# A change to a kernel

A Trainium2 kernel in raw Bass for eight cores. Each change is traced through the code before it is run; then its result is given, and at the end why.

## The inputs

From the reference program:

~~~python
D_MODEL = 1024
BATCH = 1
SEQ = 1024
DEPTH = 2
N_MIXERS = 4
HEAD_DIM = 64
N_HEADS = D_MODEL // HEAD_DIM
D_FF = 4 * D_MODEL
Q_BLOCK = 128
ROPE_THETA = 500000.0
ROT_DIM = HEAD_DIM // 4
RMS_EPS = 1e-6
NEG_INF = -1e30
FORCE_SCORE = 1e9
POOL_WINDOWS = (2, 4, 8, 16)
POOL_GROUP = D_MODEL // len(POOL_WINDOWS)
CONV_WIDTH = 3
NSA_KV_HEADS = 4
NSA_GROUP = N_HEADS // NSA_KV_HEADS
CMP_BLOCK = 32
CMP_STRIDE = 16
SLC_BLOCK = 64
SLC_TOPK = 16
WIN = 512
CMP_HIDDEN = 256
kernel_name = "hybrid_fox_pool_conv_nsa_trunk"
~~~

The reference program's inputs, by name, type and shape, before any split over the cores:

~~~text
x: float32 [1, 1024, 1024]
positions: int32 [1024]
l0_norm_mix: float32 [1024]
l0_fox_w_qkv: float32 [1024, 3072]
l0_fox_w_f: float32 [1024, 16]
l0_fox_b_f: float32 [16]
l0_fox_w_o: float32 [1024, 1024]
l0_norm_mlp: float32 [1024]
l0_mlp_w1: float32 [1024, 4096]
l0_mlp_w2: float32 [4096, 1024]
l1_norm_mix: float32 [1024]
l1_pool_w: float32 [4, 256, 256]
l1_pool_scale: float32 [1024]
l1_norm_mlp: float32 [1024]
l1_mlp_w1: float32 [1024, 4096]
l1_mlp_w2: float32 [4096, 1024]
l2_norm_mix: float32 [1024]
l2_conv_w_in: float32 [1024, 3072]
l2_conv_w: float32 [3, 1024]
l2_conv_w_out: float32 [1024, 1024]
l2_norm_mlp: float32 [1024]
l2_mlp_w1: float32 [1024, 4096]
l2_mlp_w2: float32 [4096, 1024]
l3_norm_mix: float32 [1024]
l3_nsa_w_in: float32 [1024, 2608]
l3_nsa_cmp_pe_k: float32 [32, 64]
l3_nsa_cmp_w1_k: float32 [2048, 256]
l3_nsa_cmp_w2_k: float32 [256, 64]
l3_nsa_cmp_pe_v: float32 [32, 64]
l3_nsa_cmp_w1_v: float32 [2048, 256]
l3_nsa_cmp_w2_v: float32 [256, 64]
l3_nsa_w_o: float32 [1024, 1024]
l3_norm_mlp: float32 [1024]
l3_mlp_w1: float32 [1024, 4096]
l3_mlp_w2: float32 [4096, 1024]
final_norm: float32 [1024]
~~~

## The kernel

This version passes the check below. Parts that the changes do not touch are left out, as marked.

~~~python
from contextlib import ExitStack
import numpy as np
import concourse.bass as bass
from concourse import mybir
F32 = mybir.dt.float32
F32R = mybir.dt.float32r
ACT = mybir.ActivationFunctionType
ALU = mybir.AluOpType
CORES = 8
T = 1024
D = 1024
P = 128
KD = D // P
HEADS = 16
HD = 64
PAIRS = HEADS // 2
FF = 4096
NF = FF // P
WINDOWS = (2, 4, 8, 16)
HALO = max(WINDOWS)
OWN = T // CORES
QN = OWN + HALO
Q2 = 2 * QN
FIRST_Q = T - QN
NT = T // P
HALF = 512
VQ = 256
VG = VQ + HEADS
V0_ORDER = (4, 5, 6, 7, 0, 1, 2, 3)
X_PIECES = [(0, HALF, HALF + 2 * P), (0, HALF + 2 * P, T), (0, 0, HALF)] + [(k, 0, T) for k in range(1, KD)]
FIRST_PIECES = len(X_PIECES) - KD + 1
SCALE = HD ** -0.5
EPS = 1e-6
NEG = -1e30
KB = 1024
ARENA = 206 * KB
RING_A, RING_B = 4, 16
SQ_BUFS = 3
SPLIT_AHEAD = 14
STAT_AT = 14
O_EARLY = 2
O_AHEAD = 5
O_LAST = 4
GROUP = HALF // P
GROUPS = NF // GROUP
FIRST_GROUPS = 3
KPAIRS = KD // 2
POOL_AT = 6
POOL_EARLY = 1
POOL_BEFORE_STAT = 2
WINDOWS_AHEAD = 5
FIRST_LIMIT = 8
FIRST_AHEAD = 2
UP1_AHEAD = 15
TAIL_AHEAD = 8
def unit_order():
    order = [("k", 0), ("q", 0)]
    for p in range(PAIRS - 1):
        order += [("q", p + 1), ("k", p + 1)]
        if p in (2, 4):
            order += [("v", p // 2, 0), ("v", p // 2, 1)]
    order += [("v", 3, 0), ("v", 3, 1)]
    order += [("o", j) for j in range(KD)]
# ... lines 64 to 76 left out
UNITS = unit_order()
U = {name: n for n, name in enumerate(UNITS)}
FIRST_B = U["o", 0]
UP1_ORDER = [name for name in UNITS if name[0] == "up1"]
def build(nc, weights, w_vg, x_t, x_own, b_f, gains, pool_scale, key_cols, mask, tri_in, ident_in, band_in, band_halo_in,
          gain_out, out):
    ctx = ExitStack()
    with ctx:
        def sem(name):
            return ctx.enter_context(nc.semaphore(name))
        base = (nc.sbuf_base + 31) // 32 * 32
        ctx.enter_context(nc.sbuf_tensor("arena", [P, ARENA // 4], F32))
        def at(name, shape, dt, off):
            return nc.alloc_sbuf_tensor_at(name, shape, dt, offset=base + off)
        ident = at("ident", [P, P], F32, 0)
# ... lines 92 to 102 left out
        pool_rstd = at("pool_rstd", [P, 2], F32, 6784)
        band_halo = at("window_band_halo", [HALO, len(WINDOWS) * HALO], F32, 6848)
        xr = at("residual", [P, KD * QN], F32, 7 * KB)
        sq_r = at("residual_squares", [P, KD * QN], F32, 7 * KB + 4608)
        GT = NT * HEADS
# ... lines 108 to 111 left out
        XG = 16 * KB
        xg = at("x_gain_parts", [P, 2 * KD * T], F32R, XG)
        VK = 80 * KB
# ... lines 115 to 120 left out
        RA = 112 * KB
        LP = 144 * KB
# ... lines 123 to 131 left out
        OT = 180 * KB
        o_t = at("attn_out_parts", [P, PAIRS * Q2], F32R, OT)
        HT = 189 * KB
        q_hi = [at(f"q_hi{i}", [P, Q2], F32R, HT + 1152 * i) for i in range(2)]
        q_lo = [at(f"q_lo{i}", [P, Q2], F32R, HT + 2304 + 1152 * i) for i in range(2)]
        SC = HT + 4608
# ... lines 138 to 141 left out
        row_inv = at("row_inv", [P, QN], F32, SC + 7488)
        o_f32 = at("attn_out_f32", [P, QN], F32, SC + 8064)
        q_half = at("q_half", [P, QN], F32, SC + 8640)
        q_f32 = at("q_f32", [P, QN], F32, SC + 9216)
        diag = at("rstd_diagonals", [P, 2 * P], F32, SC)
        h_t = at("h_parts", [P, KD * Q2], F32R, HT)
        g_t = at("pool_in_parts", [P, KD * Q2], F32R, OT)
        hid = at("hidden_parts", [P, NF * Q2], F32R, LP)
        z_hi, z_lo = (at(n, [P, D], F32R, HT + 4 * KB * i) for i, n in enumerate(("pool_z_hi", "pool_z_lo")))
        m_t = at("mlp1_in_parts", [P, KD * 2 * OWN], F32R, LP)
        band_hi, band_lo = (at(n, [P, len(WINDOWS) * OWN], F32R, LP + 8 * KB + 2 * KB * i) for i, n in enumerate(
            ("window_band_hi", "window_band_lo")))
        band_halo_hi, band_halo_lo = (at(n, [HALO, len(WINDOWS) * HALO], F32R, LP + 12 * KB + 256 * i) for i, n in enumerate(
            ("window_band_halo_hi", "window_band_halo_lo")))
        hid1 = [at(f"hidden_parts_1_{i}", [P, GROUP * 2 * OWN], F32R, LP + 18 * KB + 4 * KB * i) for i in range(3)]
        gain_row = at("gain_row", [P, D], F32, LP + 32 * KB)
        hid_nat = [at(f"hidden_nat{i}", [P, HALF], F32, OT + 2 * KB * i) for i in range(3)]
        x_nat = at("x_nat", [P, D], F32, HT)
        y_nat = at("y_nat", [P, D], F32, HT + 4 * KB)
        S2 = 198 * KB
        half_sb = [at(f"half_sb{i}", [P, 2 * QN], F32, S2 + 1152 * i) for i in range(2)]
        act_sb = [at(f"act_sb{i}", [P, 2 * QN], F32, S2 + 2304 + 1152 * i) for i in range(3)]
        both_sb = at("down_halves", [P, 2 * QN], F32, S2)
        z_halo = [[at(f"pool_z_halo{g}_{part}", [HALO, 2 * P], F32R, off) for part, off in enumerate(offs)] for g, offs in enumerate(
            ((S2 + 1152, S2 + 2176), (S2 + 3200, S2 + 4224), (S2 + 6400, HT + 8 * KB), (1536, 2560)))]
        y_sq = at("y_squares", [P, HALF], F32, S2)
        st_row = at("rstd_own_row", [P, QN], F32, S2 + 5760)
        st_ms = at("own_mean_square", [P, QN], F32, 1536)
        def ring_slot(n, off):
            return (at(f"w_raw{n}", [P, 1024], F32, off), at(f"w_lo{n}", [P, 1024], F32R, off),
                    at(f"w_hi{n}", [P, 1024], F32R, off + 4 * KB))
        ring_a = [ring_slot(f"a{i}", RA + 8 * KB * i) for i in range(RING_A)]
        a_places = [RA + 8 * KB * ((FIRST_B + i + RING_A - 1) % RING_A) for i in range(RING_A)]
        b_places = a_places[0:2] + [VK + 24 * KB, VK + 16 * KB] + a_places[2:4] + [XG + 8 * KB * i for i in range(8)]
        b_places += [VK, VK + 8 * KB]
        ring_b = [ring_slot(f"b{i}", off) for i, off in enumerate(b_places)]
        def slot_of(u):
            return ring_a[(u + RING_A - 1) % RING_A] if u < FIRST_B else ring_b[(u - FIRST_B) % RING_B]
        ps = ctx.enter_context(nc.psum_tensor("acc", [P, 8 * HALF], F32))
        def bank(b, n=HALF):
            return ps[:, b * HALF:b * HALF + n]
# ... lines 183 to 203 left out
        max_step, max_done, sub_done, exp_done = sem("max_step"), sem("max_done"), sem("sub_done"), sem("exp_done")
        p_hi_done, p_lo_done = sem("p_hi_done"), sem("p_lo_done")
        sum_step, sum_full, sum_packed, inv_done = sem("sum_step"), sem("sum_full"), sem("sum_packed"), sem("inv_done")
        pv_full, o_done, o_hi_done, o_lo_done = sem("pv_full"), sem("o_done"), sem("o_hi_done"), sem("o_lo_done")
        o_full, dn0_full, z_full = sem("o_full"), sem("dn0_full"), sem("z_full")
        x1_step, x2_step, x3_done = sem("x1_step"), sem("x2_step"), sem("x3_done")
        h_hi, h_lo, g_hi, g_lo, m_hi, m_lo = (sem(n) for n in ("h_hi", "h_lo", "g_hi", "g_lo", "m_hi", "m_lo"))
        sq1_step, sq2_done, sq2_added, sq3_done = (sem(n) for n in ("sq1_step", "sq2_done", "sq2_added", "sq3_done"))
        o_stat, dn0_stat, pool_stat = sem("o_stat"), sem("dn0_stat"), sem("pool_stat")
        inv1_step, inv3_step = sem("inv1_step"), sem("inv3_step")
        up_full, up_half, up_sum, up_relu, up_sq, hid_hi, hid_lo = (sem(n) for n in (
            "up_full", "up_half", "up_sum", "up_relu", "up_sq", "hid_hi", "hid_lo"))
        z_hi_done, z_lo_done, band_hi_done, band_lo_done, pooled = (sem(n) for n in (
            "z_hi_done", "z_lo_done", "band_hi_done", "band_lo_done", "pooled"))
        nat_full, nat_done = sem("nat_full"), sem("nat_done")
        relu1, sq1, turned, hid1_hi, hid1_lo = (sem(n) for n in ("relu1", "relu1_squared", "turned", "hid1_hi", "hid1_lo"))
        dn_full, y_sum, ss_done, fin_step, fin_rt = (sem(n) for n in ("dn_full", "y_sum", "ss_done", "fin_step", "fin_rt"))
        y_gain, y_done = sem("y_gain"), [sem(f"y_done{i}") for i in range(2)]
        y_out = [sem(f"y_out{i}") for i in range(2)]
        block = ctx.enter_context(nc.Block())
        proj = [("v", 0, t) for t in V0_ORDER] + [("k", 0, 0), ("q", 0), ("k", 0, 1)]
        for p in range(PAIRS - 1):
            proj += [("k", p + 1, 0), ("q", p + 1), ("k", p + 1, 1)]
            if p in (2, 4):
                proj += [("v", p // 2, t) for t in range(NT)]
        proj += [("v", 3, t) for t in range(NT)]
        PROJ = {name: n for n, name in enumerate(proj)}
        K1_BANK = 3
        LAST_V_BANKS = (4, 5, 0, 1, 2, 3, 4, 5)
# ... lines 233 to 240 left out
        def proj_bank(n):
            return proj_banks[n]
        PV_BANKS = [6] * (PAIRS - 1) + [4]
        O_BANKS, DN0_BANKS = tuple(range(KD)), (6, 7)
        O_STAT_BANK, DN0_STAT_BANKS, POOL_STAT_BANK = 7, (4, 5), 5
        def z_psum(g):
            return bank(g)[:, 0:2 * P], bank(g)[0:HALO, 2 * P:4 * P]
        def pooled_psum(j):
            return bank(4 + j % 4, P)
        BAND_HALVES = [slice(i * 2 * OWN, (i + 1) * 2 * OWN) for i in range(2)]
        SS = VG + 16
        def xr_cols(j, first=0):
            return slice(j * QN + first, (j + 1) * QN)
        def tokens3(a, n, j0, j1, c0, c1):
            return a[:, :].rearrange("p (k n) -> p k n", n=n)[:, j0:j1, c0:c1]
        def up_banks(i):
            v = ps[:, 2 * (i % 3) * HALF:(2 * (i % 3) + 2) * HALF].rearrange("p (b n) -> p b n", n=HALF)
            return v[:, :, 0:QN], v[:, :, QN:Q2]
# ... lines 259 to 268 left out
            if what == "dn0":
                parts = NF // KD - 1
                return (dn0_used, parts * name[1] + name[2] + 1) if name[2] < parts else (dn0_full, name[1] + 1)
            if what == "pool":
                return z_full, 2 * name[1] + 2
            if what == "up1":
                return up1_used, UP1_ORDER.index(name) + 1
            return dn1_used, name[1] + 1
        def split_limits():
            limits = {}
            for j in range(KD):
                limits["o", j] = U["o", 0] + min(O_AHEAD + j, KD + O_LAST)
                limits["dn0", j] = U["dn0", j, 0] + NF // KD + SPLIT_AHEAD - 3
            limits["dn0", KD - 1] = limits["dn0", KD - 2]
            for j in range(KD):
                limits["pool", j] = limits["dn0", KD - 1] + max(0, j - WINDOWS_AHEAD + 1)
            for i in range(NF // 2):
                limits["up0", i, 0] = U["up0", 2 * i] + min(5 + i, SPLIT_AHEAD)
                limits["up0", i, 1] = U["up0", 2 * i] + 1 + min(5 + i, SPLIT_AHEAD)
            limits["first"] = U["up1", FIRST_GROUPS - 1, KPAIRS - 1] + FIRST_LIMIT
            limits["up1", FIRST_GROUPS - 1] = limits["first"] + FIRST_AHEAD
            for c in range(FIRST_GROUPS, GROUPS):
                limits["up1", c] = U["up1", c, KPAIRS - 1] + 1 + UP1_AHEAD
            limits["up1", GROUPS - 1] = U["dn1", (GROUPS - FIRST_GROUPS - 1) * GROUP] + TAIL_AHEAD
            for c in range(GROUPS - FIRST_GROUPS, GROUPS):
# ... lines 294 to 296 left out
        LIMIT = split_limits()
        @block.sync
        def _(sp):
            def load_unit(u):
# ... lines 301 to 306 left out
                else:
# ... lines 308 to 314 left out
                    elif b < RING_B - 2:
                        sp.wait_ge(proj_full, len(proj))
                    elif b < RING_B:
                        sp.wait_ge(pv_full, PAIRS)
# ... lines 319 to 336 left out
            sp.dma_start(band[:, :], band_in).then_inc(band_s, 16)
            sp.dma_start(band_halo[:, :], band_halo_in).then_inc(band_halo_s, 16)
            for u in range(1, RING_A):
                load_unit(u)
            sp.wait_ge(ncol_done, 1)
            sp.dma_start(xr[:, :], x_own).then_inc(xr_s, 16)
            for u in range(4, len(UNITS)):
                load_unit(u)
                if u == U["up1", FIRST_GROUPS, 0]:
                    sp.wait_ge(dn0_full, KD)
                    sp.dma_start(gain_row[:, :], gain_out.to_broadcast([P, D])).then_inc(gout_s, 16)
            for i in range(2):
# ... lines 349 to 353 left out
        def _(gp):
            gp.memset(ones[:, :], 1.0).then_inc(consts_ready, 1)
            for i in range(2):
                gp.memset(q_hi[i][:, :].bitcast(F32), 0.0).then_inc(q_zeroed, 1)
                gp.memset(q_lo[i][:, :].bitcast(F32), 0.0).then_inc(q_zeroed, 1)
            gp.memset(gate_e[:, 0:HEADS], 0.0).then_inc(e_zeroed, 1)
            for p in range(PAIRS):
                gp.wait_ge(max_step, 3 * p + 3)
                gp.partition_all_reduce(max_all[:, :], max_tmp[p % 2][:, 0:Q2], P, bass.bass_isa.ReduceOp.max).then_inc(max_done, 1)
            n = KD * QN
            gp.wait_ge(x1_step, 2 * KD)
            gp.wait_ge(up_full, 4)
            gp.tensor_tensor(sq_r[:, :], xr[:, :], xr[:, :], ALU.mult).then_inc(sq1_step, 1)
            for step in range(3):
                n //= 2
                gp.wait_ge(sq1_step, step + 1)
                gp.tensor_tensor(sq_r[:, 0:n], sq_r[:, 0:n], sq_r[:, n:2 * n], ALU.add).then_inc(sq1_step, 1)
            for j in range(1, KD - 1):
                if j == 1:
                    gp.wait_ge(sq2_done, 1)
                else:
                    gp.wait_ge(sq2_added, j - 1)
                gp.wait_ge(sq2_done, j + 1)
                gp.tensor_tensor(sq_r[:, 0:QN], sq_r[:, 0:QN], sq_r[:, j * QN:(j + 1) * QN], ALU.add).then_inc(sq2_added, 1)
        def split_wait(eng, u):
            if u < FIRST_B:
                eng.wait_ge(w_in_a[(u + RING_A - 1) % RING_A], 16 * (u // RING_A + 1))
            else:
                b = u - FIRST_B
                eng.wait_ge(w_in_b[b % RING_B], 16 * (b // RING_B + 1))
        @block.scalar
        def _(act):
            split_at = [0]
            def split_until(n):
                for u in range(split_at[0], min(n, len(UNITS))):
                    raw, _, hi = slot_of(u)
                    split_wait(act, u)
                    act.activation(hi[:, :], raw[:, :], ACT.Copy).then_inc(w_hi, 1)
                    split_at[0] = u + 1
            def root(i, n, ms, rt):
                act.wait_ge(ms_done, i + 1)
                act.activation(rt[:, 0:n], ms[:, 0:n], ACT.Sqrt).then_inc(rt_done, 1)
            def v_part(q, t):
                n = PROJ["v", q, t]
                act.wait_ge(proj_full, n + 1)
                if q == 0:
                    act.wait_ge(gate_step, 1)
                elif t == 0:
                    act.wait_ge(pv_full, 2 * q)
                act.activation(v_hi[:, t * VQ:(t + 1) * VQ], bank(proj_bank(n), VQ), ACT.Copy,
                               scale=rstd_col[:, t:t + 1]).then_inc(v_hi_done, 1)
            def k_part(p, c):
                n = PROJ["k", p, c]
                act.wait_ge(proj_full, n + 1)
                act.activation(k_hi[:, c * HALF:(c + 1) * HALF], bank(proj_bank(n)), ACT.Copy).then_inc(k_hi_done, 1)
            def q_parts(p):
                n = PROJ["q", p]
                act.wait_ge(proj_full, n + 1)
                if p:
                    act.wait_ge(q_step, 2 * p - 1)
                act.activation(q_half[:, :], ps[:, proj_bank(n) * HALF + QN:proj_bank(n) * HALF + Q2], ACT.Copy).then_inc(q_half_done, 1)
                act.wait_ge(q_step, 2 * p + 2)
                if p == 0:
                    act.wait_ge(q_zeroed, 4)
                for half in range(2):
                    r = slice(half * HD, (half + 1) * HD)
                    act.activation(q_hi[p % 2][r, half * QN:(half + 1) * QN], q_f32[r, :], ACT.Copy).then_inc(q_hi_done, 1)
            act.wait_ge(consts_ready, 1)
            act.activation(fin[:, 6:7], ones[:, 0:1], ACT.Sqrt).then_inc(consts_ready, 1)
            act.wait_ge(gains_s, 16)
            for n, (k, c0, c1) in enumerate(X_PIECES):
                act.wait_ge(x_in[n], 16)
                act.activation(xg[:, k * T + c0:k * T + c1], x_stage[k][:, c0:c1], ACT.Copy, scale=gain_sb[:, k:k + 1]).then_inc(xg_hi, 1)
                if n == 0 or k:
                    c = slice(k * VG, (k + 1) * VG)
                    act.wait_ge(vg_in[k], 16)
                    act.activation(vg_hi[:, c], vg_raw[:, c], ACT.Copy).then_inc(vg_hi_done, 1)
                if n < FIRST_PIECES - 1:
                    continue
# ... lines 433 to 437 left out
            act.wait_ge(ident_s, 16)
            act.activation(mask_r[:, :], mask_f32[:, :], ACT.Copy).then_inc(consts_ready, 1)
            act.activation(ident_r[:, :], ident[:, :], ACT.Copy).then_inc(consts_ready, 1)
            root(0, NT, tok_stat[:, 0:NT], tok_stat[:, NT:2 * NT])
            for t in V0_ORDER:
# ... lines 443 to 446 left out
            act.wait_ge(gate_act, 1)
            act.activation(gate_l[:, :], gate_l[:, :], ACT.Exp, scale=-1.0).then_inc(gate_act, 1)
            act.wait_ge(gate_act, 2)
            act.activation(gate_l[:, :], gate_l[:, :], ACT.Ln, bias=1.0).then_inc(gate_act, 1)
            act.wait_ge(row_full, 1)
            act.activation(rstd_row[:, :], bank(6)[:, 2 * P - QN:2 * P], ACT.Copy).then_inc(row_done, 1)
            k_part(0, 0)
            q_parts(0)
            split_until(4)
            k_part(0, 1)
            for p in range(PAIRS):
# ... lines 458 to 462 left out
                for t in range(NT):
                    s = NT * p + t
                    act.wait_ge(s_full, s + 1)
                    for half in range(2):
                        c0 = (s % 4) * HALF + half * QN
                        act.activation(lg[:, t * Q2 + half * QN:t * Q2 + (half + 1) * QN], ps[:, c0:c0 + QN], ACT.Identity,
                                       bias=ncol[:, t * HEADS + 2 * p + half:t * HEADS + 2 * p + half + 1],
                                       scale=key_scale[:, t:t + 1]).then_inc(s_used, 1)
                def pack_sums(pair):
                    act.wait_ge(sum_full, pair + 1)
                    if pair:
                        act.wait_ge(inv_done, pair)
                    for half in range(2):
                        r = slice(half * HD, (half + 1) * HD)
                        act.activation(sum_own[r, :], bank(7)[r, half * QN:(half + 1) * QN], ACT.Copy).then_inc(sum_packed, 1)
                def attn_out(pair):
                    act.wait_ge(o_done, 2 * pair + 2)
                    act.activation(o_t[:, pair * Q2:pair * Q2 + QN], o_f32[:, :], ACT.Copy).then_inc(o_hi_done, 1)
                def probs(h):
                    act.wait_ge(sub_done, 2 * p + h + 1)
                    c = slice(h * NT * Q2 // 2, (h + 1) * NT * Q2 // 2)
                    act.activation(lg[:, c], lg[:, c], ACT.Exp).then_inc(exp_done, 1)
                def prob_part(h):
                    c = slice(h * NT * Q2 // 2, (h + 1) * NT * Q2 // 2)
                    act.wait_ge(exp_done, 2 * p + h + 1)
                    act.activation(p_hi[p % 2][:, c], lg[:, c], ACT.Copy).then_inc(p_hi_done, 1)
                if p < PAIRS - 1:
                    if p >= 2:
# ... lines 491 to 524 left out
            for j in range(KD):
                split_until(LIMIT["o", j])
                act.wait_ge(x1_step, 2 * j + 2)
                act.activation(h_t[:, j * Q2:j * Q2 + QN], xr[:, xr_cols(j)], ACT.Copy, scale=gain_sb[:, KD + j:KD + j + 1]).then_inc(h_hi, 1)
            def hid_part(i):
                act.wait_ge(up_sq, i + 1)
                act.activation(tokens3(hid, Q2, 2 * i, 2 * i + 2, 0, QN), act_sb[i % 3][:, :].rearrange("p (b n) -> p b n", n=QN),
                               ACT.Copy).then_inc(hid_hi, 1)
            act.activation(fin[:, 6:7], ones[:, 0:1], ACT.Sqrt).then_inc(consts_ready, 1)
            for i in range(NF // 2):
                a = act_sb[i % 3]
                act.wait_ge(up_full, i + 1)
                if i >= 2:
                    act.wait_ge(up_sum, i - 1)
                act.activation(half_sb[i % 2][:, :].rearrange("p (b n) -> p b n", n=QN), up_banks(i)[1], ACT.Copy).then_inc(up_half, 1)
                if i:
                    hid_part(i - 1)
                split_until(LIMIT["up0", i, 0])
                act.wait_ge(up_sum, i + 1)
                act.activation(a[:, :], a[:, :], ACT.Relu).then_inc(up_relu, 1)
                split_until(LIMIT["up0", i, 1])
                act.wait_ge(up_relu, i + 1)
                act.activation(a[:, :], a[:, :], ACT.Square).then_inc(up_sq, 1)
            hid_part(NF // 2 - 1)
            def z_part(g):
                act.wait_ge(z_full, g + 1)
                own, halo = z_psum(g)
                act.activation(z_hi[:, g * 2 * P:(g + 1) * 2 * P], own, ACT.Copy).then_inc(z_hi_done, 1)
                act.activation(z_halo[g][0][:, :], halo, ACT.Copy).then_inc(z_hi_done, 1)
            for j in range(KD):
                act.wait_ge(x2_step, 3 * j + 3)
                act.activation(sq_r[:, j * QN:(j + 1) * QN], xr[:, xr_cols(j)], ACT.Square).then_inc(sq2_done, 1)
                act.activation(g_t[:, j * Q2:j * Q2 + QN], xr[:, xr_cols(j)], ACT.Copy,
                               scale=gain_sb[:, 2 * KD + j:2 * KD + j + 1]).then_inc(g_hi, 1)
                if j == POOL_AT:
                    for g in range(POOL_EARLY):
                        z_part(g)
                split_until(LIMIT["dn0", j])
            for g in range(POOL_EARLY, POOL_BEFORE_STAT):
                z_part(g)
            root(1, 2, tok_stat, tok_stat[:, NT:2 * NT])
            act.wait_ge(rstd_done, 2)
            act.wait_ge(band_s, 16)
            act.wait_ge(band_halo_s, 16)
            for c in BAND_HALVES:
                act.activation(band_hi[:, c], band[:, c], ACT.Copy, scale=pool_rstd[:, 0:1]).then_inc(band_hi_done, 1)
                if c.start == 0:
                    act.activation(band_halo_hi[:, :], band_halo[:, :], ACT.Copy, scale=pool_rstd[0:HALO, 1:2]).then_inc(band_hi_done, 1)
            for g in range(POOL_BEFORE_STAT, len(WINDOWS)):
                z_part(g)
            for j in range(KD):
                act.wait_ge(x3_done, j + 1)
                act.activation(m_t[:, j * 2 * OWN:j * 2 * OWN + OWN], xr[:, xr_cols(j, HALO)], ACT.Copy,
                               scale=gain_sb[:, 3 * KD + j:3 * KD + j + 1]).then_inc(m_hi, 1)
                act.activation(sq_r[:, j * OWN:(j + 1) * OWN], xr[:, xr_cols(j, HALO)], ACT.Square).then_inc(sq3_done, 1)
                split_until(LIMIT["pool", j])
            split_until(LIMIT["first"])
            for b in range(2):
                act.wait_ge(nat_full, b + 1)
                act.activation(x_nat[:, b * HALF:(b + 1) * HALF], bank(4 + b), ACT.Copy).then_inc(nat_done, 1)
            def positive(c):
                act.wait_ge(up1_used, UP1_ORDER.index(("up1", c, KPAIRS - 1)) + 1)
                if c >= 3:
                    act.wait_ge(turned, c - 2)
                act.activation(hid_nat[c % 3][:, :], bank(c % 4), ACT.Relu).then_inc(relu1, 1)
                act.wait_ge(relu1, c + 1)
                act.activation(hid_nat[c % 3][:, :], hid_nat[c % 3][:, :], ACT.Square).then_inc(sq1, 1)
            def hid1_part(c):
                act.wait_ge(turned, c + 1)
                if c >= 3:
                    act.wait_ge(dn1_used, GROUP * (c - 2))
                act.activation(tokens3(hid1[c % 3], 2 * OWN, 0, GROUP, 0, OWN), bank(4 + c % 2).rearrange("p (i n) -> p i n", n=OWN),
                               ACT.Copy).then_inc(hid1_hi, 1)
            for c in range(FIRST_GROUPS):
                positive(c)
# ... lines 600 to 615 left out
            act.wait_ge(y_gain, 1)
            act.activation(y_nat[:, 0:HALF], y_nat[:, 0:HALF], ACT.Copy, scale=fin[:, 6:7]).then_inc(y_done[0], 1)
        @block.vector
        def _(dve):
            split_at = [0]
            def split_until(n):
                for u in range(split_at[0], min(n, len(UNITS))):
                    raw, lo, hi = slot_of(u)
                    dve.wait_ge(w_hi, u + 1)
                    dve.tensor_tensor(lo[:, :], raw[:, :], hi[:, :].bitcast(F32), ALU.subtract).then_inc(w_lo, 1)
                    split_at[0] = u + 1
            def rstd(i, full, src, n, ms, rt, r0, nw, dst):
                dve.wait_ge(*full)
                dve.tensor_scalar(ms[:, 0:n], src, 1.0 / D, EPS, ALU.mult, ALU.add).then_inc(ms_done, 1)
                dve.wait_ge(rt_done, i + 1)
                dve.reciprocal(r0[:, 0:n], rt[:, 0:n]).then_inc(newton, 1)
                dve.wait_ge(newton, 4 * i + 1)
                dve.tensor_tensor(nw[:, 0:n], ms[:, 0:n], r0[:, 0:n], ALU.mult).then_inc(newton, 1)
                dve.wait_ge(newton, 4 * i + 2)
                dve.tensor_tensor(nw[:, 0:n], nw[:, 0:n], r0[:, 0:n], ALU.mult).then_inc(newton, 1)
                dve.wait_ge(newton, 4 * i + 3)
                dve.tensor_scalar(nw[:, 0:n], nw[:, 0:n], -0.5, 1.5, ALU.mult, ALU.add).then_inc(newton, 1)
                dve.wait_ge(newton, 4 * i + 4)
                dve.tensor_tensor(dst, r0[:, 0:n], nw[:, 0:n], ALU.mult).then_inc(rstd_done, 1)
            def v_part(q, t):
                dve.wait_ge(v_hi_done, NT * q + (V0_ORDER.index(t) if q == 0 else t) + 1)
                c = slice(t * VQ, (t + 1) * VQ)
                dve.scalar_tensor_tensor(v_lo[:, c], bank(proj_bank(PROJ["v", q, t]), VQ), rstd_col[:, t:t + 1],
                                         v_hi[:, c].bitcast(F32), ALU.mult, ALU.subtract).then_inc(v_lo_done, 1)
            def k_part(p, c):
                dve.wait_ge(k_hi_done, 2 * p + c + 1)
                cols = slice(c * HALF, (c + 1) * HALF)
                dve.tensor_tensor(k_lo[:, cols], bank(proj_bank(PROJ["k", p, c])), k_hi[:, cols].bitcast(F32),
                                  ALU.subtract).then_inc(k_lo_done, 1)
            def q_parts(p):
                dve.wait_ge(q_half_done, p + 1)
                dve.tensor_tensor(q_f32[:, :], bank(proj_bank(PROJ["q", p]), QN), q_half[:, :], ALU.add).then_inc(q_step, 1)
                dve.wait_ge(q_step, 2 * p + 1)
                if p == 0:
                    dve.wait_ge(row_done, 1)
                dve.tensor_tensor(q_f32[:, :], q_f32[:, :], rstd_row[:, :], ALU.mult).then_inc(q_step, 1)
                for half in range(2):
                    r, c = slice(half * HD, (half + 1) * HD), slice(half * QN, (half + 1) * QN)
                    dve.wait_ge(q_hi_done, 2 * p + half + 1)
                    dve.tensor_tensor(q_lo[p % 2][r, c], q_f32[r, :], q_hi[p % 2][r, c].bitcast(F32), ALU.subtract).then_inc(q_lo_done, 1)
            def squares_sum(k):
                if k >= 2:
                    dve.wait_ge(sq_added, k - 1)
                dve.wait_ge(sq_done, k + 1)
                dve.tensor_tensor(sq_sum[:, :], (sq_x[0] if k == 1 else sq_sum)[:, :], sq_x[k % SQ_BUFS][:, :], ALU.add).then_inc(sq_added, 1)
            for n, (k, c0, c1) in enumerate(X_PIECES):
                dve.wait_ge(xg_hi, n + 1)
# ... lines 668 to 717 left out
            def inverse_sums(p):
                dve.wait_ge(sum_packed, 2 * p + 2)
                dve.reciprocal(row_inv[:, :], sum_own[:, :]).then_inc(inv_done, 1)
            def attn_out(p):
                dve.wait_ge(inv_done, p + 1)
                dve.wait_ge(pv_full, p + 1)
                if p:
                    dve.wait_ge(o_lo_done, p)
                for half in range(2):
                    r, c = slice(half * HD, (half + 1) * HD), slice(half * QN, (half + 1) * QN)
                    dve.tensor_tensor(o_f32[r, :], bank(PV_BANKS[p])[r, c], row_inv[r, :], ALU.mult).then_inc(o_done, 1)
            def attn_part(p):
                dve.wait_ge(o_hi_done, p + 1)
                dve.tensor_tensor(o_t[:, p * Q2 + QN:(p + 1) * Q2], o_f32[:, :], o_t[:, p * Q2:p * Q2 + QN].bitcast(F32),
                                  ALU.subtract).then_inc(o_lo_done, 1)
            for p in range(PAIRS):
# ... lines 734 to 742 left out
                def shifted(h):
                    dve.wait_ge(max_done, p + 1)
                    v = lg[:, :].rearrange("p (t n) -> p t n", n=Q2)[:, h * NT // 2:(h + 1) * NT // 2, :]
                    dve.tensor_tensor(v, v, max_all[:, :].unsqueeze(1).broadcast_to([P, NT // 2, Q2]),
                                      ALU.subtract).then_inc(sub_done, 1)
                def sums():
                    n = NT * Q2
                    dve.wait_ge(exp_done, 2 * p + 2)
                    if p:
                        dve.wait_ge(sum_full, p)
                    for step in range(3):
                        n //= 2
                        if step:
                            dve.wait_ge(sum_step, 3 * p + step)
                        a = lg if step == 0 else sum_tmp
                        dve.tensor_tensor(sum_tmp[:, 0:n], a[:, 0:n], a[:, n:2 * n], ALU.add).then_inc(sum_step, 1)
                def prob_part(h):
                    c = slice(h * NT * Q2 // 2, (h + 1) * NT * Q2 // 2)
                    dve.wait_ge(p_hi_done, 2 * p + h + 1)
                    dve.tensor_tensor(p_lo[p % 2][:, c], lg[:, c], p_hi[p % 2][:, c].bitcast(F32), ALU.subtract).then_inc(p_lo_done, 1)
                if p < PAIRS - 1:
                    if p >= 2:
# ... lines 765 to 805 left out
            for j in range(KD):
# ... lines 807 to 814 left out
                dve.scalar_tensor_tensor(h_t[:, j * Q2 + QN:(j + 1) * Q2], x, gain_sb[:, KD + j:KD + j + 1],
                                         h_t[:, j * Q2:j * Q2 + QN].bitcast(F32), ALU.mult, ALU.subtract).then_inc(h_lo, 1)
            def hid_part(i):
                dve.wait_ge(hid_hi, i + 1)
                dve.tensor_tensor(tokens3(hid, Q2, 2 * i, 2 * i + 2, QN, Q2), act_sb[i % 3][:, :].rearrange("p (b n) -> p b n", n=QN),
                                  tokens3(hid, Q2, 2 * i, 2 * i + 2, 0, QN).bitcast(F32), ALU.subtract).then_inc(hid_lo, 1)
            for i in range(NF // 2):
                dve.wait_ge(up_half, i + 1)
                if i >= 3:
                    dve.wait_ge(hid_lo, i - 2)
                dve.tensor_tensor(act_sb[i % 3][:, :].rearrange("p (b n) -> p b n", n=QN), up_banks(i)[0],
                                  half_sb[i % 2][:, :].rearrange("p (b n) -> p b n", n=QN), ALU.add).then_inc(up_sum, 1)
# ... lines 827 to 829 left out
                split_until(LIMIT["up0", i, 1])
                if i == STAT_AT // 2 + 2:
                    dve.wait_ge(o_stat, 1)
                    dve.tensor_scalar(st_ms[:, :], bank(O_STAT_BANK, QN), 1.0 / D, EPS, ALU.mult, ALU.add).then_inc(inv1_step, 1)
                    dve.wait_ge(inv1_step, 1)
                    dve.reciprocal(st_row[:, :], st_ms[:, :]).then_inc(inv1_step, 1)
            hid_part(NF // 2 - 1)
            def z_part(g):
                own, halo = z_psum(g)
                c = slice(g * 2 * P, (g + 1) * 2 * P)
                dve.wait_ge(z_hi_done, 2 * g + 2)
                dve.tensor_tensor(z_lo[:, c], own, z_hi[:, c].bitcast(F32), ALU.subtract).then_inc(z_lo_done, 1)
                dve.tensor_tensor(z_halo[g][1][:, :], halo, z_halo[g][0][:, :].bitcast(F32), ALU.subtract).then_inc(z_lo_done, 1)
            dve.wait_ge(inv1_step, 2)
            for j in range(KD):
                x = xr[:, xr_cols(j)]
                dve.wait_ge(dn0_full, j + 1)
                dve.tensor_tensor(both_sb[:, :].rearrange("p (b n) -> p b n", n=QN),
                                  bank(DN0_BANKS[j % 2], Q2).rearrange("p (b n) -> p b n", n=QN),
                                  st_row[:, :].unsqueeze(1).broadcast_to([P, 2, QN]), ALU.mult).then_inc(x2_step, 1)
                for half in range(2):
                    dve.wait_ge(x2_step, 3 * j + 1 + half)
                    dve.tensor_tensor(x, both_sb[:, half * QN:(half + 1) * QN], x, ALU.add).then_inc(x2_step, 1)
                dve.wait_ge(g_hi, j + 1)
                dve.scalar_tensor_tensor(g_t[:, j * Q2 + QN:(j + 1) * Q2], x, gain_sb[:, 2 * KD + j:2 * KD + j + 1],
                                         g_t[:, j * Q2:j * Q2 + QN].bitcast(F32), ALU.mult, ALU.subtract).then_inc(g_lo, 1)
                if j == POOL_AT:
                    for g in range(POOL_EARLY):
                        z_part(g)
                split_until(LIMIT["dn0", j])
            rstd(1, (dn0_stat, 2), ps[:, :].rearrange("p (b n) -> p b n", n=HALF)[:, DN0_STAT_BANKS[0]:DN0_STAT_BANKS[1] + 1, 0], 2, *(tok_stat[:, i * NT:(i + 1) * NT] for i in range(4)), pool_rstd[:, :])
            dve.wait_ge(rstd_done, 2)
            for i, c in enumerate(BAND_HALVES):
                dve.wait_ge(band_hi_done, 1 if i == 0 else 3)
                dve.scalar_tensor_tensor(band_lo[:, c], band[:, c], pool_rstd[:, 0:1], band_hi[:, c].bitcast(F32), ALU.mult,
                                         ALU.subtract).then_inc(band_lo_done, 1)
                if i == 0:
                    dve.wait_ge(band_hi_done, 2)
                    dve.scalar_tensor_tensor(band_halo_lo[:, :], band_halo[:, :], pool_rstd[0:HALO, 1:2],
                                             band_halo_hi[:, :].bitcast(F32), ALU.mult, ALU.subtract).then_inc(band_lo_done, 1)
            z_part(POOL_EARLY)
            def m_part(j):
                dve.wait_ge(m_hi, j + 1)
                dve.scalar_tensor_tensor(m_t[:, j * 2 * OWN + OWN:(j + 1) * 2 * OWN], xr[:, xr_cols(j, HALO)],
                                         gain_sb[:, 3 * KD + j:3 * KD + j + 1], m_t[:, j * 2 * OWN:j * 2 * OWN + OWN].bitcast(F32),
                                         ALU.mult, ALU.subtract).then_inc(m_lo, 1)
            dve.wait_ge(pscale_s, 16)
            for j in range(KD):
                x = xr[:, xr_cols(j, HALO)]
                dve.wait_ge(pooled, j + 1)
                dve.scalar_tensor_tensor(x, pooled_psum(j), pscale_sb[:, j:j + 1], x, ALU.mult, ALU.add).then_inc(x3_done, 1)
                if POOL_EARLY + j + 1 < len(WINDOWS):
                    z_part(POOL_EARLY + j + 1)
# ... lines 883 to 886 left out
            def hid1_part(c):
                dve.wait_ge(hid1_hi, c + 1)
                h = hid1[c % 3]
                dve.tensor_tensor(tokens3(h, 2 * OWN, 0, GROUP, OWN, 2 * OWN), bank(4 + c % 2).rearrange("p (i n) -> p i n", n=OWN),
                                  tokens3(h, 2 * OWN, 0, GROUP, 0, OWN).bitcast(F32), ALU.subtract).then_inc(hid1_lo, 1)
            split_until(LIMIT["first"])
            split_until(LIMIT["up1", FIRST_GROUPS - 1])
# ... lines 894 to 930 left out
        def _(pe):
            xg_hi_t = lambda k, c0, n: xg[:, k * T + c0:k * T + c0 + n]
            xg_lo_t = lambda k, c0, n: xg[:, (KD + k) * T + c0:(KD + k) * T + c0 + n]
            def bank_free(n):
                if proj_bank(n) < 4:
                    pairs = proj[n][1] if proj[n][0] == "k" else PAIRS
                    pe.wait_ge(s_used, 2 * (NT * pairs - 3 + proj_bank(n)))
                    return
                name = proj[max(m for m in range(n) if proj_bank(m) == proj_bank(n))]
                pe.wait_ge(*{"v": lambda: (v_lo_done, NT * name[1] + (V0_ORDER.index(name[2]) if name[1] == 0 else name[2]) + 1),
                             "k": lambda: (k_lo_done, 2 * name[1] + name[2] + 1),
                             "q": lambda: (q_step, 2 * name[1] + 1)}[name[0]]())
# ... lines 943 to 986 left out
            def sums(p):
                pe.wait_ge(sum_step, 3 * p + 3)
                if p:
                    pe.wait_ge(sum_packed, 2 * p)
                pe.matmul(bank(7, Q2), ones[:, :], sum_tmp[:, 0:Q2], start=True, stop=True).then_inc(sum_full, 1)
# ... lines 992 to 1025 left out
            def token_step(dst, w, lo, hi, src, k, first, last):
                wide = lambda: pe.matmul(dst[:, 0:Q2], hi[:, w], src[:, k * Q2:(k + 1) * Q2], start=first, stop=last)
                if first:
                    wide()
                mm = pe.matmul(dst[:, 0:QN], lo[:, w], src[:, k * Q2:k * Q2 + QN], start=False, stop=False)
                return mm if first else wide()
# ... lines 1032 to 1084 left out
            def attn_product(j, k):
                u = U["o", j]
                _, lo, hi = slot_of(u)
                if k == 0:
                    pe.wait_ge(w_lo, u + 1)
                if j == 0 or k == PAIRS - 1:
                    pe.wait_ge(o_lo_done, k + 1)
                mm = token_step(bank(O_BANKS[j]), slice(k * P, (k + 1) * P), lo, hi, o_t, k, k == 0, k == PAIRS - 1)
                if k == PAIRS - 1:
                    mm.then_inc(o_full, 1)
# ... lines 1095 to 1124 left out
            def pool_product(g):
# ... lines 1126 to 1128 left out
                pe.wait_ge(g_lo, 2 * g + 2)
                pe.wait_ge(up_sum, NF // 2)
                for out_z, first, last in zip(z_psum(g), (HALO, 0), (QN, HALO)):
                    for kt in range(2):
                        x = (2 * g + kt) * Q2
                        c = slice(((g % 2) * 2 + kt) * 2 * P, ((g % 2) * 2 + kt + 1) * 2 * P)
                        x_hi, x_lo = g_t[:, x + first:x + last], g_t[:, x + QN + first:x + QN + last]
                        pe.matmul(out_z, x_hi, hi[:, c], start=(kt == 0), stop=False)
                        pe.matmul(out_z, x_lo, hi[:, c], start=False, stop=False)
                        mm = pe.matmul(out_z, x_hi, lo[:, c], start=False, stop=(kt == 1))
                mm.then_inc(z_full, 1)
            def pool_windows(j):
                g = j // 2
                out_p = pooled_psum(j)
                halo_p = out_p[:, 0:HALO]
                own, halo = slice(g * OWN, (g + 1) * OWN), slice(g * HALO, (g + 1) * HALO)
                z, zh = slice(j * P, (j + 1) * P), slice(j % 2 * P, (j % 2 + 1) * P)
                pe.wait_ge(z_lo_done, 2 * g + 2)
                pe.wait_ge(band_lo_done, 2 if g < 2 else 3)
                if j >= 4:
                    pe.wait_ge(x3_done, j - 3)
                pe.matmul(out_p, z_hi[:, z], band_hi[:, own], start=True, stop=False)
                pe.matmul(halo_p, z_halo[g][0][:, zh], band_halo_hi[:, halo], start=False, stop=False)
                pe.matmul(halo_p, z_halo[g][0][:, zh], band_halo_lo[:, halo], start=False, stop=False)
                pe.matmul(halo_p, z_halo[g][1][:, zh], band_halo_hi[:, halo], start=False, stop=False)
                pe.matmul(out_p, z_hi[:, z], band_lo[:, own], start=False, stop=False)
                pe.matmul(out_p, z_lo[:, z], band_hi[:, own], start=False, stop=True).then_inc(pooled, 1)
            pe.wait_ge(inv1_step, 1)
            for j in range(KD):
                if j >= 2:
                    pe.wait_ge(x2_step, 3 * (j - 2) + 1)
                for part in range(NF // KD):
                    u = U["dn0", j, part]
                    _, lo, hi = slot_of(u)
                    pe.wait_ge(w_lo, u + 1)
                    for kk in range(KD):
                        k = part * KD + kk
                        if j == 0 and k % 2 == 0:
                            pe.wait_ge(hid_lo, k // 2 + 1)
                        mm = token_step(bank(DN0_BANKS[j % 2]), slice(kk * P, (kk + 1) * P), lo, hi, hid, k, k == 0, k == NF - 1)
                    mm.then_inc(*((dn0_used, 1) if part < NF // KD - 1 else (dn0_full, 1)))
                if j == POOL_AT:
                    for g in range(POOL_EARLY):
                        pool_product(g)
            def stat(first, last, start):
                for i, c in enumerate((HALO, 0)):
                    mm = pe.matmul(bank(DN0_STAT_BANKS[i], 1), sq_r[:, first + c:first + c + P], ones[:, 0:1], start=start, stop=last)
                mm.then_inc(dn0_stat, 1)
# ... lines 1177 to 1198 left out
            def turn(c):
                pe.wait_ge(sq1, c + 1)
                if c >= 2:
                    pe.wait_ge(hid1_lo, c - 1)
                else:
                    pe.wait_ge(nat_done, c + 1)
                if c == 1:
                    pe.wait_ge(inv3_step, 1)
                for i in range(GROUP):
                    mm = pe.transpose(bank(4 + c % 2)[:, i * P:(i + 1) * P], hid_nat[c % 3][:, i * P:(i + 1) * P], ident[:, :])
                mm.then_inc(turned, 1)
# ... lines 1210 to 1229 left out
            for j in range(KD + WINDOWS_AHEAD):
                if j < KD:
                    pool_windows(j)
                if j >= WINDOWS_AHEAD:
                    k = j - WINDOWS_AHEAD
                    pe.wait_ge(m_lo, k + 1)
                    for c in range(FIRST_GROUPS):
                        if k == 0:
                            pe.wait_ge(z_lo_done, 2 * c + 2)
                        up_group(c, k)
            pe.wait_ge(rstd_done, 2)
# ... lines 1241 to 1277 left out
    def tiles(w, c0, n):
        return w.reshape(-1, P, w.shape[1])[:, :, c0:c0 + n].transpose(1, 0, 2).reshape(P, -1)
# ... lines 1280 to 1285 left out
        "dn0": lambda j, part: tiles(w2_0[part * D:(part + 1) * D], j * P, P),
# ... lines 1287 to 1291 left out
def kernel(**inputs):
# ... lines 1293 to 1307 left out
    for core in range(CORES):
# ... lines 1309 to 1320 left out
    args = [nc.dram_tensor(f"in_{n}", cores[0][n].shape, F32, kind="ExternalInput").ap() for n in names]
    args.append(nc.dram_tensor("out", (OWN, D), F32, kind="ExternalOutput").ap())
# ... lines 1323 to 1326 left out
~~~

## The check

Each version is built for the chip and then run in the instruction-level simulator with its race detector on. The run must end, and the outputs must be finite and agree with the reference within bounds. A version can fail by a data race, a semaphore race, a deadlock, NaN or inf, wrong values, a read of memory that it has not written, or a refusal by the build. The simulator fills memory that was never written with NaN and refuses most reads of bytes that still belong to an earlier tile.

## Change 1, to the kernel above

~~~diff
--- before.py
+++ after.py
@@ -42,13 +42,15 @@
 O_AHEAD = 5
 O_LAST = 4
 GROUP = HALF // P
+STACK = (slice(0, HALO), slice(32, 32 + HALO), slice(64, 64 + HALO))
+STACKED = STACK[2].stop
 GROUPS = NF // GROUP
 FIRST_GROUPS = 3
 KPAIRS = KD // 2
 POOL_AT = 6
 POOL_EARLY = 1
 POOL_BEFORE_STAT = 2
-WINDOWS_AHEAD = 5
+WINDOWS_AHEAD = 4
 FIRST_LIMIT = 8
 FIRST_AHEAD = 2
 UP1_AHEAD = 15
@@ -151,8 +153,7 @@
         m_t = at("mlp1_in_parts", [P, KD * 2 * OWN], F32R, LP)
         band_hi, band_lo = (at(n, [P, len(WINDOWS) * OWN], F32R, LP + 8 * KB + 2 * KB * i) for i, n in enumerate(
             ("window_band_hi", "window_band_lo")))
-        band_halo_hi, band_halo_lo = (at(n, [HALO, len(WINDOWS) * HALO], F32R, LP + 12 * KB + 256 * i) for i, n in enumerate(
-            ("window_band_halo_hi", "window_band_halo_lo")))
+        band_stack = at("window_band_halo_parts", [STACKED, len(WINDOWS) * HALO], F32R, LP + 12 * KB)
         hid1 = [at(f"hidden_parts_1_{i}", [P, GROUP * 2 * OWN], F32R, LP + 18 * KB + 4 * KB * i) for i in range(3)]
         gain_row = at("gain_row", [P, D], F32, LP + 32 * KB)
         hid_nat = [at(f"hidden_nat{i}", [P, HALF], F32, OT + 2 * KB * i) for i in range(3)]
@@ -162,8 +163,8 @@
         half_sb = [at(f"half_sb{i}", [P, 2 * QN], F32, S2 + 1152 * i) for i in range(2)]
         act_sb = [at(f"act_sb{i}", [P, 2 * QN], F32, S2 + 2304 + 1152 * i) for i in range(3)]
         both_sb = at("down_halves", [P, 2 * QN], F32, S2)
-        z_halo = [[at(f"pool_z_halo{g}_{part}", [HALO, 2 * P], F32R, off) for part, off in enumerate(offs)] for g, offs in enumerate(
-            ((S2 + 1152, S2 + 2176), (S2 + 3200, S2 + 4224), (S2 + 6400, HT + 8 * KB), (1536, 2560)))]
+        z_stack = [at(f"pool_z_halo_parts{g}", [STACKED, 2 * P], F32R, off) for g, off in enumerate(
+            (S2 + 1152, S2 + 3200, S2 + 6400, 1536))]
         y_sq = at("y_squares", [P, HALF], F32, S2)
         st_row = at("rstd_own_row", [P, QN], F32, S2 + 5760)
         st_ms = at("own_mean_square", [P, QN], F32, 1536)
@@ -213,8 +214,9 @@
         inv1_step, inv3_step = sem("inv1_step"), sem("inv3_step")
         up_full, up_half, up_sum, up_relu, up_sq, hid_hi, hid_lo = (sem(n) for n in (
             "up_full", "up_half", "up_sum", "up_relu", "up_sq", "hid_hi", "hid_lo"))
-        z_hi_done, z_lo_done, band_hi_done, band_lo_done, pooled = (sem(n) for n in (
-            "z_hi_done", "z_lo_done", "band_hi_done", "band_lo_done", "pooled"))
+        stacks_zeroed = sem("stacks_zeroed")
+        z_hi_done, z_lo_done, z_twice_done, band_hi_done, band_lo_done, pooled = (sem(n) for n in (
+            "z_hi_done", "z_lo_done", "z_twice_done", "band_hi_done", "band_lo_done", "pooled"))
         nat_full, nat_done = sem("nat_full"), sem("nat_done")
         relu1, sq1, turned, hid1_hi, hid1_lo = (sem(n) for n in ("relu1", "relu1_squared", "turned", "hid1_hi", "hid1_lo"))
         dn_full, y_sum, ss_done, fin_step, fin_rt = (sem(n) for n in ("dn_full", "y_sum", "ss_done", "fin_step", "fin_rt"))
@@ -278,7 +280,7 @@
             limits = {}
             for j in range(KD):
                 limits["o", j] = U["o", 0] + min(O_AHEAD + j, KD + O_LAST)
-                limits["dn0", j] = U["dn0", j, 0] + NF // KD + SPLIT_AHEAD - 3
+                limits["dn0", j] = U["dn0", j, 0] + NF // KD + SPLIT_AHEAD - 3 + (j >= POOL_AT)
             limits["dn0", KD - 1] = limits["dn0", KD - 2]
             for j in range(KD):
                 limits["pool", j] = limits["dn0", KD - 1] + max(0, j - WINDOWS_AHEAD + 1)
@@ -368,6 +370,10 @@
                 n //= 2
                 gp.wait_ge(sq1_step, step + 1)
                 gp.tensor_tensor(sq_r[:, 0:n], sq_r[:, 0:n], sq_r[:, n:2 * n], ALU.add).then_inc(sq1_step, 1)
+            gp.wait_ge(hid_lo, NF // 2)
+            gp.wait_ge(inv1_step, 2)
+            for g in range(len(WINDOWS)):
+                gp.memset(z_stack[g][:, :].bitcast(F32), 0.0).then_inc(stacks_zeroed, 1)
             for j in range(1, KD - 1):
                 if j == 1:
                     gp.wait_ge(sq2_done, 1)
@@ -375,6 +381,8 @@
                     gp.wait_ge(sq2_added, j - 1)
                 gp.wait_ge(sq2_done, j + 1)
                 gp.tensor_tensor(sq_r[:, 0:QN], sq_r[:, 0:QN], sq_r[:, j * QN:(j + 1) * QN], ALU.add).then_inc(sq2_added, 1)
+            gp.wait_ge(dn0_full, KD)
+            gp.memset(band_stack[:, :].bitcast(F32), 0.0).then_inc(stacks_zeroed, 1)
         def split_wait(eng, u):
             if u < FIRST_B:
                 eng.wait_ge(w_in_a[(u + RING_A - 1) % RING_A], 16 * (u // RING_A + 1))
@@ -548,9 +556,11 @@
             hid_part(NF // 2 - 1)
             def z_part(g):
                 act.wait_ge(z_full, g + 1)
+                act.wait_ge(stacks_zeroed, len(WINDOWS))
                 own, halo = z_psum(g)
                 act.activation(z_hi[:, g * 2 * P:(g + 1) * 2 * P], own, ACT.Copy).then_inc(z_hi_done, 1)
-                act.activation(z_halo[g][0][:, :], halo, ACT.Copy).then_inc(z_hi_done, 1)
+                act.activation(z_stack[g][STACK[0], :], halo, ACT.Copy).then_inc(z_hi_done, 1)
+                act.activation(z_stack[g][STACK[2], :], halo, ACT.Copy).then_inc(z_twice_done, 1)
             for j in range(KD):
                 act.wait_ge(x2_step, 3 * j + 3)
                 act.activation(sq_r[:, j * QN:(j + 1) * QN], xr[:, xr_cols(j)], ACT.Square).then_inc(sq2_done, 1)
@@ -569,7 +579,9 @@
             for c in BAND_HALVES:
                 act.activation(band_hi[:, c], band[:, c], ACT.Copy, scale=pool_rstd[:, 0:1]).then_inc(band_hi_done, 1)
                 if c.start == 0:
-                    act.activation(band_halo_hi[:, :], band_halo[:, :], ACT.Copy, scale=pool_rstd[0:HALO, 1:2]).then_inc(band_hi_done, 1)
+                    act.wait_ge(stacks_zeroed, len(WINDOWS) + 1)
+                    for r in STACK[0:2]:
+                        act.activation(band_stack[r, :], band_halo[:, :], ACT.Copy, scale=pool_rstd[0:HALO, 1:2]).then_inc(band_hi_done, 1)
             for g in range(POOL_BEFORE_STAT, len(WINDOWS)):
                 z_part(g)
             for j in range(KD):
@@ -839,7 +851,7 @@
                 c = slice(g * 2 * P, (g + 1) * 2 * P)
                 dve.wait_ge(z_hi_done, 2 * g + 2)
                 dve.tensor_tensor(z_lo[:, c], own, z_hi[:, c].bitcast(F32), ALU.subtract).then_inc(z_lo_done, 1)
-                dve.tensor_tensor(z_halo[g][1][:, :], halo, z_halo[g][0][:, :].bitcast(F32), ALU.subtract).then_inc(z_lo_done, 1)
+                dve.tensor_tensor(z_stack[g][STACK[1], :], halo, z_stack[g][STACK[0], :].bitcast(F32), ALU.subtract).then_inc(z_lo_done, 1)
             dve.wait_ge(inv1_step, 2)
             for j in range(KD):
                 x = xr[:, xr_cols(j)]
@@ -858,16 +870,16 @@
                         z_part(g)
                 split_until(LIMIT["dn0", j])
             rstd(1, (dn0_stat, 2), ps[:, :].rearrange("p (b n) -> p b n", n=HALF)[:, DN0_STAT_BANKS[0]:DN0_STAT_BANKS[1] + 1, 0], 2, *(tok_stat[:, i * NT:(i + 1) * NT] for i in range(4)), pool_rstd[:, :])
+            z_part(POOL_EARLY)
             dve.wait_ge(rstd_done, 2)
             for i, c in enumerate(BAND_HALVES):
-                dve.wait_ge(band_hi_done, 1 if i == 0 else 3)
+                dve.wait_ge(band_hi_done, 1 if i == 0 else 4)
                 dve.scalar_tensor_tensor(band_lo[:, c], band[:, c], pool_rstd[:, 0:1], band_hi[:, c].bitcast(F32), ALU.mult,
                                          ALU.subtract).then_inc(band_lo_done, 1)
                 if i == 0:
                     dve.wait_ge(band_hi_done, 2)
-                    dve.scalar_tensor_tensor(band_halo_lo[:, :], band_halo[:, :], pool_rstd[0:HALO, 1:2],
-                                             band_halo_hi[:, :].bitcast(F32), ALU.mult, ALU.subtract).then_inc(band_lo_done, 1)
-            z_part(POOL_EARLY)
+                    dve.scalar_tensor_tensor(band_stack[STACK[2], :], band_halo[:, :], pool_rstd[0:HALO, 1:2],
+                                             band_stack[STACK[0], :].bitcast(F32), ALU.mult, ALU.subtract).then_inc(band_lo_done, 1)
             def m_part(j):
                 dve.wait_ge(m_hi, j + 1)
                 dve.scalar_tensor_tensor(m_t[:, j * 2 * OWN + OWN:(j + 1) * 2 * OWN], xr[:, xr_cols(j, HALO)],
@@ -1144,13 +1156,13 @@
                 own, halo = slice(g * OWN, (g + 1) * OWN), slice(g * HALO, (g + 1) * HALO)
                 z, zh = slice(j * P, (j + 1) * P), slice(j % 2 * P, (j % 2 + 1) * P)
                 pe.wait_ge(z_lo_done, 2 * g + 2)
+                pe.wait_ge(z_twice_done, g + 1)
+                pe.wait_ge(band_hi_done, 3)
                 pe.wait_ge(band_lo_done, 2 if g < 2 else 3)
                 if j >= 4:
                     pe.wait_ge(x3_done, j - 3)
                 pe.matmul(out_p, z_hi[:, z], band_hi[:, own], start=True, stop=False)
-                pe.matmul(halo_p, z_halo[g][0][:, zh], band_halo_hi[:, halo], start=False, stop=False)
-                pe.matmul(halo_p, z_halo[g][0][:, zh], band_halo_lo[:, halo], start=False, stop=False)
-                pe.matmul(halo_p, z_halo[g][1][:, zh], band_halo_hi[:, halo], start=False, stop=False)
+                pe.matmul(halo_p, z_stack[g][:, zh], band_stack[:, halo], start=False, stop=False)
                 pe.matmul(out_p, z_hi[:, z], band_lo[:, own], start=False, stop=False)
                 pe.matmul(out_p, z_lo[:, z], band_hi[:, own], start=False, stop=True).then_inc(pooled, 1)
             pe.wait_ge(inv1_step, 1)
~~~

### Trace

1. The diff, in order.
- Constants: `STACK` = rows 0:16, 32:48, 64:80; `STACKED` = 80; `WINDOWS_AHEAD` 5 to 4.
- SBUF: `band_stack` [80, 64] at LP+12 KB replaces two tensors; `z_stack[g]` [80, 256] at S2+1152, S2+3200, S2+6400 and 1536 replaces `z_halo`.
- Semaphores: `stacks_zeroed`, `z_twice_done`.
- Split limits: `dn0` gains one unit from j = 6.
- GpSimd: four memsets of `z_stack` before the sq2 additions, one of `band_stack` after them.
- Scalar: `z_part` waits for zeros and copies the halo twice; the band halo is copied twice.
- Vector: halo low part to rows 32:48; band low part to rows 64:80; `z_part(1)` moves ahead; the second band wait becomes 4.
- Tensor: two new waits; three halo matmuls become one.

2. Does one product equal three? Rows of `z_stack` hold hi, lo, hi. Rows of `band_stack` hold hi, hi, lo. The sum is z_hi·b_hi + z_lo·b_hi + z_hi·b_lo, the same three terms. Rows 16:32 and 48:64 are zeroed in both. `lhsT` is [80,128] and `rhs` [80,16], output [128,16] within one bank. `start=False` follows the wide `start=True` product on that bank, so the columns accumulate. The values agree.

3. Are the zeros safe against earlier tenants? `half_sb` spans S2 to S2+2304 and `act_sb` to S2+5760. `gp.wait_ge(hid_lo, NF // 2)` needs 16, and the last `hid_lo` follows `hid_hi` 16 and every `up_sum`. `st_ms` at 1536 to 2112 is last read by the reciprocal that brings `inv1_step` to 2, also waited for. `st_row` ends at S2+6336, below S2+6400, and `both_sb` ends at S2+1152, exactly where stack 0 begins. S2+7424 is 205.25 KB, inside 206 KB. Other tenants of 1536:2560 are in lines left out and are not guessed.

4. `band_stack` lies within `hid` (LP to LP+36 KB). `gp.wait_ge(dn0_full, KD)` orders its memset after the last `hid` matmul. It takes 256 bytes at LP+12 KB, above `band_lo` (which ends there) and below `hid1` at LP+18 KB. Nothing overlaps.

5. Is there a cycle through GpSimd? The z memsets need only `hid_lo` and `inv1_step`, both produced before the Vector `dn0` loop. Additions for j = 1..6 need `sq2_done` up to 7. Scalar increments that to 7 in iteration j = 6 before its `z_part(0)`, which needs `stacks_zeroed` 4, already obtainable. The fifth memset needs `dn0_full` 8, and Scalar wants it only after root(1). No cycle. The count is raised by GpSimd alone, with the fifth increment after the fourth.

6. Band counts: Scalar increments `band_hi_done` for half 0, row block 0, row block 1 and half 1, reaching 4. Vector waits 1, 2, then 4. Tensor waits 3, which covers row block 1; the half 1 hi part is covered through `band_lo_done` 3 for g ≥ 2. `band_lo_done` 2 covers rows 64:80. The counts match.

7. Vector's moved `z_part(1)` waits `z_hi_done` 4. Scalar runs `z_part(1)` before `root(1, ...)`, so the Vector `rstd` that precedes it can finish and the wait is met.

8. Operands: the outputs start at partitions 0, 32, 64. Each Vector instruction with two SBUF inputs starts both on quadrant 0 (`band_halo`, `band_stack[STACK[0]]`, the scalar at 0:16), so the different-quadrant case of the Trainium skill's Vector page does not arise. The halo subtraction has one PSUM input. GpSimd memsets touch SBUF only.

9. Split limits: with U = U["dn0", 6, 0], the j = 6 limit is U+4+11+1 = U+16, so its last unit U+15 shares a ring slot with U-1, which is used by the end of `dn0` j = 5. At pool j = 7 the limit is U+20; unit U+19 shares with U+3, already used. No new wait on a later matmul appears in the printed lines.

10. Who reads PSUM bank g during `z_part(g)`? Scalar now issues:
`act.activation(z_stack[g][STACK[0], :], halo, ACT.Copy).then_inc(z_hi_done, 1)`
`act.activation(z_stack[g][STACK[2], :], halo, ACT.Copy).then_inc(z_twice_done, 1)`
For g = 0 the first raises `z_hi_done` to 2. The second then reads `halo`, which is `bank(0)[0:HALO, 256:512]`, quadrant 0.

11. What holds Vector back? Only `dve.wait_ge(z_hi_done, 2 * g + 2)`, which is 2 for g = 0. It then reads `own`, `bank(0)[:, 0:256]` on all partitions, and then `halo` itself. Vector has no wait on `z_twice_done`; only Tensor waits for it. So Scalar's second read and Vector's reads start from the same event, in bank 0, quadrant 0. Before the change the last Scalar read of the bank was the one raising the count to 2g+2, so the two engines took turns.

12. Do two reads matter? The Trainium skill's PSUM page says that a Scalar read with a Vector read on the same bank and quadrant collides, even on disjoint columns. Could anything else order them? At g = 0 Vector reaches `z_part(0)` after `g_lo` 7; that follows Scalar's j = 6 `g_hi`, before Scalar's `z_part`, so Vector can be waiting already. At g = 1 Vector may be late because of `rstd`, yet `rstd` waits on Scalar's root issued after `z_part(1)`. Its `rt_done` follows the g = 1 second copy in strict FIFO, so that trip may close. For g = 2 and 3 Vector waits after `x3_done` steps, with no link to the second copy either.

13. Does the second copy race with later writers? Tensor waits `z_twice_done` 3 in `pool_windows(4)` before `up_group(c, 0)` reuses banks 0 to 2, and 4 in `pool_windows(6)`. Those writes are ordered; the fault stays between Scalar and Vector.

14. Weighing: arithmetic, zeroing, counts and slots close on printed lines. The unordered pair is met first at g = 0, in bank 0, and is present on every run as a missing order. The remaining doubt is whether the detector counts two reads as a bank conflict. The forecast is a PSUM bank conflict between Scalar's `STACK[2]` copy and Vector's `z_lo` subtraction.

Verdict before the run: it fails with a data race (chance of passing: 17 in 100).

### Result

The version failed with a data race.

~~~text
PsumBankConflict: PSUM bank conflict (core 0): DVE READ(acc) and the earlier Activation READ(acc) both use PSUM bank 0, partitions 0-31, and nothing orders them: the earlier instruction is Activation instruction #477 and engine DVE is only synchronized with Activation instructions through #476.
Prior Instruction I-1535 : ACT Activation out=[dt.float32r@pool_z_halo_parts0_139_set+16384:[[256, 16], [1, 256]]] in=[dt.float32@acc_set+256:[[4096, 16], [1, 256]], 0, 1, 0] func=ActivationFunctionType.Copy  update:S[z_twice_done]++1
Current Instruction I-2670 : DVE TensorTensor wait:S[z_hi_done]>=2 out=[dt.float32r@pool_z_lo_119_set:[[1024, 128], [1, 256]]] in=[dt.float32@acc_set:[[4096, 128], [1, 256]], dt.float32@pool_z_hi_118_set:[[1024, 128], [1, 256]]] op=AluOpType.subtract  update:S[z_lo_done]++1
~~~

## Trying a fix

Step 11 of the trace found it. The message's Activation #477 is the `STACK[2]` copy that raises `z_twice_done`; DVE, synchronized through #476, waits for `z_hi_done` 2 only. Vector's `z_part` must also wait for `z_twice_done` at `g + 1`, which covers all four groups before either bank read.

~~~diff
--- before.py
+++ after.py
@@ -851,4 +851,5 @@
                 c = slice(g * 2 * P, (g + 1) * 2 * P)
                 dve.wait_ge(z_hi_done, 2 * g + 2)
+                dve.wait_ge(z_twice_done, g + 1)
                 dve.tensor_tensor(z_lo[:, c], own, z_hi[:, c].bitcast(F32), ALU.subtract).then_inc(z_lo_done, 1)
                 dve.tensor_tensor(z_stack[g][STACK[1], :], halo, z_stack[g][STACK[0], :].bitcast(F32), ALU.subtract).then_inc(z_lo_done, 1)
~~~

`z_twice_done` rises once per group, in group order, so `g + 1` orders both Vector reads after all three Scalar reads of bank g. Scalar's `z_part` waits only for `z_full` and `stacks_zeroed`, and groups 0 and 1 precede `root`, so no cycle appears on the printed lines. No space or other count changes. The remaining risk is a second fault hidden by the first, such as a left-out tenant of the early zeroed bytes; it weighs modestly. Chance of passing: 82 in 100.

The patched version passed the check.

The run confirms that the added wait removes the reported conflict and that no second fault appears in the simulator; the patched version was not run on a chip. The patch cures the fault: the Scalar and Vector reads of the bank now take turns. It gives up the overlap of the second halo copy with the `z_lo` subtraction. Counting that copy in `z_hi_done`, with the waits recounted, should also mend it (not run).

## Why change 1 failed

The deciding rule comes from the message and from the Trainium skill's PSUM page: accesses of two different engines to one bank and quadrant at the same time collide, a Scalar read with a Vector read included, and the check refuses such a pair when nothing orders it. In the passing kernel Scalar's last read of the bank raised `z_hi_done` to 2g+2, so Vector's wait protected it. On a chip such a collision raises an error and mostly returns wrong data. At g = 0 Vector can already be waiting when the count reaches 2, so harm is likely there (not run).

The trace in hindsight. Steps 10 to 12 decided it, and they hold.

The doubt in step 14, whether two reads count as a bank conflict, is settled: they do. The patched version leaves the arithmetic, zeroing, band counts and split limits as they were, so the simulator accepts them.

Step 3 set aside unseen tenants of 1536:2560. Steps 9 and 13 rested partly on left-out lines, the unit order and `up_group`. The unordered trips that step 12 gives for g = 2 and 3 are not named by the message; the patched version orders every g.

To carry over. When a change adds another PSUM read on one engine, check that the next engine on that bank and quadrant is ordered after the last such read, for example by a wait on that read's own semaphore or on one raised by a later compute instruction of the same engine; two reads that overlap collide as well.
